# Layer with two feed-forward blocks around an S5 and SSD mixer

A Trainium2 kernel in Tile, and a series of changes to it. Each change is traced through the code, then its result is given.

The kernel runs a half-step feed-forward block, a mixer made of an S5 scan and four groups of a chunked SSD scan, a second feed-forward block and a final norm over 1024 prompt tokens and 8 × 4 sample tokens. Weights and activations are split into a high and a low F32R part, and `dense` forms each product from three TensorE matmuls into one PSUM bank per token block, 352 columns by default. After every unit of `dense`, `tick` serves two FIFO queues of deferred steps, queue 0 before queue 1, so that scan steps, norm steps and stores are issued between matmuls in a fixed program order. Intermediate rows travel through DRAM tiles such as `dC`, `dZ` and `dO`. Tile derives all waits from the accesses in the order in which the code issues them, so a read issued before its write is not ordered after it.

## The inputs

The reference program's inputs, by name, type and shape:

~~~text
x_prompt: float32 [1, 1024, 1024]
x_sample: float32 [8, 4, 1024]
state_s5_re: float32 [1, 8, 32, 64]
state_s5_im: float32 [1, 8, 32, 64]
state_ssd: float32 [1, 8, 24, 64, 128]
state_conv: float32 [1, 8, 3, 2560]
ffn1_norm: float32 [1, 1024]
ffn1_w_gate: float32 [1, 1024, 2816]
ffn1_w_up: float32 [1, 1024, 2816]
ffn1_w_down: float32 [1, 2816, 1024]
mix_norm: float32 [1, 1024]
w_in: float32 [1, 1024, 4632]
s5_lambda_re: float32 [1, 32, 64]
s5_lambda_im: float32 [1, 32, 64]
s5_log_step: float32 [1, 32]
s5_b_re: float32 [1, 32, 64, 16]
s5_b_im: float32 [1, 32, 64, 16]
s5_c_re: float32 [1, 32, 16, 64]
s5_c_im: float32 [1, 32, 16, 64]
s5_d: float32 [1, 32, 16]
s5_w_glu: float32 [1, 512, 512]
s5_b_glu: float32 [1, 512]
ssd_conv_w: float32 [1, 4, 2560]
ssd_conv_b: float32 [1, 2560]
ssd_dt_bias: float32 [1, 24]
ssd_a_log: float32 [1, 24]
ssd_d: float32 [1, 24]
ssd_norm: float32 [1, 1536]
w_out: float32 [1, 2048, 1024]
ffn2_norm: float32 [1, 1024]
ffn2_w_gate: float32 [1, 1024, 2816]
ffn2_w_up: float32 [1, 1024, 2816]
ffn2_w_down: float32 [1, 2816, 1024]
final_norm: float32 [1024]
~~~

## The kernel

This version passes the check below. Parts that the changes do not touch are left out, as marked.

~~~python
from collections import deque
from contextlib import ExitStack
import numpy as np
import concourse.bass as bass
import concourse.tile as tile
from concourse import mybir
F32 = mybir.dt.float32
F32R = mybir.dt.float32r
I32 = mybir.dt.int32
AF = mybir.ActivationFunctionType
ALU = mybir.AluOpType
PSUM = bass.MemoryType.PSUM
DRAM = bass.MemoryType.DRAM
T = 1056
TP = 1024
BW = 352
BLOCKS = [(0, BW), (BW, BW), (2 * BW, BW)]
KD = 8
NH = 22
G4 = 4
NG5 = 32
NPAIR = 16
EPS = 1e-6
RND = 12582912.0
ADD, SUB, MUL = ALU.add, ALU.subtract, ALU.mult
class Slots:
    def __init__(self, pool, n, shape, dt, name):
        self.free = [pool.tile(shape, dt, name=f"{name}{i}") for i in range(n)]
    def get(self):
        return self.free.pop(0)
    def put(self, *t):
        self.free.extend(t)
class Build:
    def __init__(self, tc, a, o):
        self.tc, self.nc, self.a, self.o = tc, tc.nc, a, o
        self.bg = [deque(), deque()]
        self.since = [0, 0]
    def tt(self, out, x, y, op, eng=None):
        (eng or self.nc.vector).tensor_tensor(out, x, y, op=op)
    def ts(self, out, x, s1, op0, s2=None, op1=None, eng=None):
        e = eng or self.nc.vector
        if s2 is None:
# ... lines 43 to 45 left out
    def stt(self, out, x, s, y, op0, op1):
        self.nc.vector.scalar_tensor_tensor(out, x, s, y, op0=op0, op1=op1)
    def act(self, out, x, f, **k):
        self.nc.scalar.activation(out, x, f, **k)
    def cmul(self, outr, outi, ar, ai, br, bi, t1, t2):
# ... lines 51 to 55 left out
        self.tt(outi, t1, t2, ADD)
    def later(self, gap, fn, q=0):
        self.bg[q].append((gap, fn))
    def tick(self):
        for q in range(2):
            self.since[q] += 1
            while self.bg[q] and self.since[q] >= self.bg[q][0][0]:
                _, fn = self.bg[q].popleft()
                self.since[q] = 0
                fn()
    def flush(self, q=0):
        while self.bg[q]:
            self.bg[q].popleft()[1]()
        self.since[q] = 0
    def bank(self):
        t = self.ring.popleft()
        self.ring.append(t)
        return t
    def abank(self):
        t = self.aring.popleft()
        self.aring.append(t)
        return t
    def w_pump(self):
        while True:
            did = False
            if self.wd < len(self.wseq) and self.wraw_free.free:
                ap, n = self.wseq[self.wd]
                t = self.wraw_free.get()
                self.nc.sync.dma_start(t[:, 0:n], ap)
                self.wraw[self.wd] = t
                self.wd += 1
                did = True
            if self.wp < self.wd and len(self.wsp_free.free) >= 2:
                i = self.wp
                n = self.wseq[i][1]
                raw, hi, lo = self.wraw.pop(i), self.wsp_free.get(), self.wsp_free.get()
                self.act(hi[:, 0:n], raw[:, 0:n], AF.Copy)
                self.tt(lo[:, 0:n], raw[:, 0:n], hi[:, 0:n].bitcast(F32), SUB)
                self.wt[i] = (hi, lo)
                self.wraw_free.put(raw)
                self.wp += 1
                did = True
            if not did:
                return
    def w_next(self):
        i = self.wi
        self.wi += 1
        self.w_pump()
        return i, self.wt[i]
    def w_done(self, i):
        self.wsp_free.put(*self.wt.pop(i))
    def dense(self, w, base, rhs, evac, kmajor=False, blocks=BLOCKS, M=128, step=None):
        nc = self.nc
        wh, wl = w
        K = len(rhs)
        step = M if step is None else step
        ps = {}
        def unit(k, b):
            c0, n = blocks[b]
            if k == 0:
                ps[b] = self.bank()
            p = ps[b][0:M, 0:n]
            kc = slice(base + k * step, base + k * step + M)
            xh, xl = rhs[k][0][:, c0:c0 + n], rhs[k][1][:, c0:c0 + n]
            nc.tensor.matmul(p, wh[:, kc], xh, start=(k == 0), stop=False)
            nc.tensor.matmul(p, wh[:, kc], xl, start=False, stop=False)
            nc.tensor.matmul(p, wl[:, kc], xh, start=False, stop=(k == K - 1))
            if k == K - 1:
                evac(b, c0, n, p)
            self.tick()
        if kmajor:
            for k in range(K):
                for b in range(len(blocks)):
                    unit(k, b)
        else:
            for b in range(len(blocks)):
                for k in range(K):
                    unit(k, b)
    def norm_tile(self, k, wcol, sq):
        x = self.x[k]
        hi, lo = self.xn[k]
        w = wcol[:, k:k + 1]
        self.act(hi, x, AF.Copy, scale=w)
        self.stt(lo, x, w, hi.bitcast(F32), MUL, SUB)
        if k == 0:
            self.act(self.acc, x, AF.Square)
        else:
            self.act(sq, x, AF.Square)
            self.tt(self.acc, self.acc, sq, ADD, self.nc.gpsimd)
    def rs_col(self, sums, n, y):
        nc = self.nc
        ps = self.abank()
        for c in range(9):
            m = min(128, T - c * 128)
            nc.tensor.matmul(ps[0:m, c:c + 1], sums[:, c * 128:c * 128 + m], self.ones[:, 0:1], start=True, stop=True)
        v, t = self.rv, self.rt
        nc.vector.memset(v, 1.0)
        self.ts(v[:, 0:8], ps[:, 0:8], 1.0 / n, MUL, EPS, ADD)
        self.ts(v[0:32, 8:9], ps[0:32, 8:9], 1.0 / n, MUL, EPS, ADD)
        self.act(t, v, AF.Sqrt)
        nc.vector.reciprocal(y, t)
        for _ in range(2):
            self.tt(t, y, y, MUL)
            self.tt(t, t, v, MUL)
            self.ts(t, t, -0.5, MUL, 1.5, ADD)
            self.tt(y, y, t, MUL)
    def rs_row(self, y, d):
        nc = self.nc
        ps = self.abank()
        nc.tensor.transpose(ps[0:9, 0:128], y, self.ident)
        nc.vector.tensor_copy(self.rr, ps[0:9, 0:128])
        nc.sync.dma_start(d, self.rr)
    def rs_load(self, d, dst):
        row = d.rearrange("a b -> (a b)")[0:T].rearrange("(o t) -> o t", o=1)
        self.nc.sync.dma_start(dst, row.broadcast_to([128, T]))
    def rs_steps(self, n, y, d, dst, gap0=14):
        self.later(gap0, lambda: self.rs_col(self.acc, n, y))
        self.later(3, lambda: self.rs_row(y, d))
        if dst is not None:
            self.later(0, lambda: self.rs_load(d, dst))
    def ffn(self, first, fin=None, last=None):
        nc = self.nc
        H = {}
        def gate_up(h):
            G = self.G
            i, w = self.w_next()
            def ev_gate(b, c0, n, p):
                c = slice(c0, c0 + n)
                g = self.tmp()
                self.tt(g[:, 0:n], p, self.rs[:, c], MUL)
                self.act(G[:, c], g[:, 0:n], AF.Silu)
                self.tt(G[:, c], G[:, c], self.rs[:, c], MUL, nc.gpsimd)
            self.dense(w, 0, self.xn, ev_gate, kmajor=(h == 0))
            self.w_done(i)
            i, w = self.w_next()
            hh, hl = self.H.get(), self.H.get()
            def ev_up(b, c0, n, p):
                c = slice(c0, c0 + n)
                g = self.tmp()
                self.tt(g[:, 0:n], p, G[:, c], MUL)
                self.act(hh[:, c], g[:, 0:n], AF.Copy)
                self.tt(hl[:, c], g[:, 0:n], hh[:, c].bitcast(F32), SUB)
            self.dense(w, 0, self.xn, ev_up)
            self.w_done(i)
            H[h] = (hh, hl)
        def down(hs):
            rhs = [H[h] for h in hs]
            for q in range(2):
                i, w = self.w_next()
                for mm in range(4):
                    m = q * 4 + mm
                    def ev(b, c0, n, p, m=m):
                        x = self.x[m][:, c0:c0 + n]
                        self.stt(x, p, 0.5, x, MUL, ADD)
                    self.dense(w, mm * 256, rhs, ev)
                    if fin and hs[-1] == NH - 1:
                        fin(m)
                self.w_done(i)
            for h in hs:
                self.H.put(*H.pop(h))
        for n in range(NH // 2):
            gate_up(2 * n)
            if n == 0 and first:
                first()
            if n:
                down([2 * n - 2, 2 * n - 1])
            gate_up(2 * n + 1)
        if last:
            last([H[NH - 2], H[NH - 1]])
        else:
            down([NH - 2, NH - 1])
    def tmp(self):
        t = self.tb.popleft()
        self.tb.append(t)
        return t
    def ffn_pool(self, st):
        P = st.enter_context(self.tc.tile_pool(name="ffn", bufs=1))
        self.H = Slots(P, 6, [128, T], F32R, "h")
        self.G = P.tile([128, T], F32, name="G")
        self.sq = P.tile([128, T], F32, name="sq")
        return P
    def build(self):
        tc, nc, a, o = self.tc, self.nc, self.a, self.o
        with ExitStack() as st:
            st.enter_context(tc.manual_schedule())
            P = st.enter_context(tc.tile_pool(name="all", bufs=1))
            self.D = st.enter_context(tc.tile_pool(name="dram", bufs=1, space=DRAM))
            pp = st.enter_context(tc.tile_pool(name="pp", bufs=1, space=PSUM))
            banks = [pp.tile([128, 512], F32, name=f"b{i}") for i in range(8)]
            self.ring, self.aring = deque(banks[0:6]), deque(banks[6:8])
            self.banks = banks
            xn = Slots(P, 16, [128, T], F32R, "xn")
            self.xn = [(xn.get(), xn.get()) for _ in range(KD)]
            self.x = [P.tile([128, T], F32, name=f"x{k}") for k in range(KD)]
            self.rs = P.tile([128, T], F32, name="rs")
            self.acc = P.tile([128, T], F32, name="acc")
            self.wraw_free = Slots(P, 2, [128, 1024], F32, "wr")
            self.wsp_free = Slots(P, 6, [128, 1024], F32R, "ws")
            self.tb = deque([P.tile([128, 384], F32, name=f"tb{i}") for i in range(3)])
            self.ident = P.tile([128, 128], F32, name="ident")
            self.ones = P.tile([128, 128], F32, name="ones")
            self.nrm = P.tile([128, 4, 8], F32, name="nrm")
            self.rv, self.rt = P.tile([128, 9], F32, name="rv"), P.tile([128, 9], F32, name="rt")
            self.ry, self.rr = P.tile([128, 9], F32, name="ry"), P.tile([9, 128], F32, name="rr")
            self.rsd = [self.D.tile([9, 128], F32, name=f"rsd{i}") for i in range(7)]
            self.r8, self.a4 = P.tile([128, NPAIR], F32, name="r8"), P.tile([128, 2, NPAIR], F32, name="a4")
            self.wseq, self.wd, self.wp, self.wi, self.wraw, self.wt = self.weights(), 0, 0, 0, {}, {}
            nc.scalar.dma_start(self.nrm, a["nrm"])
            for k in range(KD):
                nc.scalar.dma_start(self.x[k], a["x"][:, k, :])
            nc.vector.memset(self.ones, 1.0)
            nc.gpsimd.affine_select(self.ident, self.ones, pattern=[[-1, 128]], compare_op=ALU.is_equal, fill=0.0,
                                    base=0, channel_multiplier=1)
            with ExitStack() as ph:
                F = self.ffn_pool(ph)
                self.w_pump()
                for k in range(KD):
                    self.norm_tile(k, self.nrm[:, 0], self.sq)
                self.rs_steps(1024, self.ry, self.rsd[0], self.rs)
                self.ffn(lambda: self.s5_prep(F), lambda m: self.norm_tile(m, self.nrm[:, 1], self.sq))
                self.flush()
            self.mixer()
            with ExitStack() as ph:
                self.ffn_pool(ph)
                self.rs_steps(1024, self.ry, self.rsd[6], self.rs)
                self.ffn(None, None, self.final)
    def final(self, rhs):
        nc = self.nc
        ws = [self.w_next() for _ in range(2)]
        pend = []
        def finish(b):
            c0, n = BLOCKS[b]
            c = slice(c0, c0 + n)
            ps = self.abank()
            nc.tensor.matmul(ps[:, 0:n], self.ones, self.acc[:, c], start=True, stop=True)
            v, y, t = self.acc[:, c], self.rs[:, c], self.tmp()[:, 0:n]
            self.ts(v, ps[:, 0:n], 1.0 / 1024, MUL, EPS, ADD)
            self.act(y, v, AF.Abs_reciprocal_sqrt)
            for _ in range(2):
                self.tt(t, y, y, MUL)
                self.tt(t, t, v, MUL)
                self.ts(t, t, -0.5, MUL, 1.5, ADD)
                self.tt(y, y, t, MUL)
            for m in range(KD):
                x = self.x[m][:, c]
                self.tt(x, x, y, MUL, nc.gpsimd if m % 3 == 2 else nc.vector)
                nc.sync.dma_start(self.o["y"][:, m, c], x)
        for b in range(3):
            c0, n = BLOCKS[b]
            c = slice(c0, c0 + n)
            for m in range(KD):
                def ev(_, c0, n, p, m=m):
                    x = self.x[m][:, c]
                    self.stt(x, p, 0.5, x, MUL, ADD)
                    t = self.acc[:, c] if m == 0 else self.tmp()[:, 0:n]
                    self.act(t, x, AF.Square)
                    if m:
                        self.tt(self.acc[:, c], self.acc[:, c], t, ADD, nc.gpsimd)
                    self.act(x, x, AF.Copy, scale=self.nrm[:, 3, m:m + 1])
                self.dense(ws[m // 4][1], (m % 4) * 256, rhs, ev, blocks=[BLOCKS[b]])
            pend.append(b)
            if b:
                finish(pend.pop(0))
        finish(pend.pop(0))
        for i, _ in ws:
            self.w_done(i)
    def weights(self):
        a = self.a
        def ffn(f):
            gu, dn = a["gu" + f], a["dn" + f]
            s = []
            for n in range(NH // 2):
                s += [gu[2 * n, 0], gu[2 * n, 1]]
                if n:
                    s += [dn[n - 1, 0], dn[n - 1, 1]]
                s += [gu[2 * n + 1, 0], gu[2 * n + 1, 1]]
            return s + [dn[NH // 2 - 1, 0], dn[NH // 2 - 1, 1]]
# ... lines 333 to 339 left out
    def s5_prep(self, F):
        nc, a, D = self.nc, self.a, self.D
        L = self.later
        f = lambda name, *s, dt=F32: F.tile([128, *s], dt, name=name)
# ... lines 344 to 346 left out
        dsk = F.tile([16, NG5], F32, name="dsk")
# ... lines 348 to 354 left out
        kt = F.tile([16, 4, 240], F32, name="kt")
        kd = F.tile([16, 4, 16], F32, name="kd")
        e8 = f("e8", 2, NPAIR)
        tab = f("tab", 2, 2, 128)
        self.dV = D.tile([128, NPAIR, 2, 128], F32, name="dV")
        self.dW = D.tile([128, NPAIR, 2, 128], F32, name="dW")
        self.dT = D.tile([128, NG5, 128], F32, name="dT")
        self.dTab = D.tile([128, NPAIR, 2, 128], F32, name="dTab")
        tt, ts, stt = self.tt, self.ts, self.stt
        V = {}
        def new():
            return tiny.popleft()
        def free(*t):
            tiny.extend(t)
        def exp_(out, x):
# ... lines 370 to 383 left out
        self.i32 = f("i32", 16, dt=I32)
        def load():
            nc.sync.dma_start(par, a["s5p"])
            nc.sync.dma_start(dsk, a["s5d"])
            nc.gpsimd.memset(kt, 0.0)
# ... lines 389 to 471 left out
        def coef():
# ... lines 473 to 489 left out
            R, I = (t[:, :, None].broadcast_to(sh) for t in (fr, fi))
# ... lines 491 to 555 left out
        L(6, load)
        for fn in (mag, angle, quadrant, powers, coef):
            L(16, fn)
        for sl in range(8):
            for fn in (vees, kern, doubleus, turn):
                L(12, lambda fn=fn, sl=sl: fn(sl))
            for part in range(2):
                L(12, lambda sl=sl, part=part: table(sl, part))
    def unit(self, c, s, u1, u2):
        self.tt(u1, c, c, MUL)
        self.tt(u2, s, s, MUL)
        self.tt(u1, u1, u2, ADD)
        self.ts(u1, u1, -0.5, MUL, 1.5, ADD)
        self.tt(c, c, u1, MUL)
        self.tt(s, s, u1, MUL)
    def mixer(self):
        tc, nc, a, o, D = self.tc, self.nc, self.a, self.o, self.D
        L = self.later
        self.ring, self.aring = deque(self.banks[0:3]), deque(self.banks[3:8])
        self.dU = D.tile([128, NG5, 144], F32, name="dU")
        self.dY = D.tile([512, 8, 136], F32, name="dY")
        self.dC = D.tile([4, 5, 128, T], F32, name="dC")
        self.dZ = D.tile([4, 3, 128, T], F32, name="dZ")
        self.dO = D.tile([4, 3, 128, T], F32, name="dO")
        self.dA = D.tile([9, 24, 128], F32, name="dA")
        with ExitStack() as st:
            M = st.enter_context(tc.tile_pool(name="m1", bufs=1))
            f = lambda name, *s: M.tile([128, *s], F32, name=name)
            self.raw, self.cacc, self.csm = f("raw", 1152), f("cacc", 1083), f("csm", 32)
            cw, cb_ = f("cw", 20, 4), f("cb", 20)
            self.hist = deque(f(f"hist{i}", 8, 3) for i in range(2))
            self.cst = deque(f(f"cst{i}", 9, 3) for i in range(2))
            self.bglu, self.wn, self.dcol = f("bglu", 4), f("wn", 12), f("dcol", 12)
            self.dt, self.acum, self.dtd = f("dt", 9, 24), f("acum", 9, 24), f("dtd", 9, 24)
            self.cd, self.cds = f("cd", 8, 24), f("cds", 8, 24)
            self.cmask = f("cmask", 128)
            self.smask = M.tile([32, 32], F32, name="smask")
            self.bmask = M.tile([96, 8], F32, name="bmask")
            for t, n in ((cw, "cw"), (cb_, "cb"), (self.bglu, "bglu"), (self.wn, "wn"), (self.dcol, "dcol")):
                nc.sync.dma_start(t, a[n])
            nc.gpsimd.memset(self.raw, 0.0)
            def xbc(g, j):
                ti = 5 * g + j
                i, w = self.w_next()
                raw, ca = self.raw, self.cacc
                rb = raw[:, 1027:1083].rearrange("p (b q) -> p b q", q=7)
                hist, cst = self.hist[0], self.cst[0]
                self.hist.rotate(1)
                self.cst.rotate(1)
                nc.sync.dma_start(hist, a["hist"][:, ti])
                def ev(b, c0, n, p):
                    m = min(n, TP - c0)
                    self.tt(raw[:, 3 + c0:3 + c0 + m], p[:, 0:m], self.rs[:, c0:c0 + m], MUL)
                    if m < n:
                        v = lambda t: t.rearrange("p (b q) -> p b q", q=4)
                        self.tt(rb[:, :, 3:7], v(p[:, m:n]), v(self.rs[:, TP:T]), MUL)
                        nc.gpsimd.tensor_copy(rb[:, :, 0:3], hist)
                        nc.gpsimd.memset(raw[:, 0:3], 0.0)
                self.dense(w, 0, self.xn, ev)
                self.w_done(i)
                self.act(ca[:, 0:1080], raw[:, 0:1080], AF.Identity, scale=cw[:, ti, 0:1], bias=cb_[:, ti:ti + 1])
                def tap(k):
                    self.stt(ca[:, 0:1080], raw[:, k:1080 + k], cw[:, ti, k:k + 1], ca[:, 0:1080], MUL, ADD)
                def state():
                    nc.gpsimd.tensor_copy(cst[:, 0], raw[:, 1024:1027])
                    nc.gpsimd.tensor_copy(cst[:, 1:9], rb[:, :, 4:7])
                def out():
                    self.act(ca[:, 0:TP], ca[:, 0:TP], AF.Silu)
                    self.act(self.csm.rearrange("p (b l) -> p b l", l=4),
                             ca[:, 1027:1083].rearrange("p (b q) -> p b q", q=7)[:, :, 0:4], AF.Silu)
                    nc.scalar.dma_start(self.dC[g, j, :, 0:TP], ca[:, 0:TP])
                    nc.scalar.dma_start(self.dC[g, j, :, TP:T], self.csm)
                    nc.scalar.dma_start(o["conv"][:, ti], cst)
                L(1, lambda: (tap(1), state()), 1)
                L(2, lambda: tap(2), 1)
                L(2, lambda: tap(3), 1)
                L(2, out, 1)
            def zed(g, j):
                i, w = self.w_next()
                t = (self.raw, self.cacc)[j % 2][:, 0:T]
                def ev(b, c0, n, p):
                    self.tt(t[:, c0:c0 + n], p, self.rs[:, c0:c0 + n], MUL)
                def out():
                    self.act(t, t, AF.Silu)
                    nc.scalar.dma_start(self.dZ[g, j], t)
                self.dense(w, 0, self.xn, ev)
                self.w_done(i)
                L(2, out, 1)
            def group(g):
                for j in range(5):
                    xbc(g, j)
                for j in range(3):
                    zed(g, j)
            with ExitStack() as s5:
                S = s5.enter_context(tc.tile_pool(name="s5", bufs=1))
                us = self.raw.rearrange("p (s c) -> p s c", s=8)
                self.rs_steps(1024, self.ry, self.rsd[1], self.rs)
                for ft in range(4):
                    i, w = self.w_next()
                    def ev(b, c0, n, p):
                        m = min(n, TP - c0)
                        v = lambda t: t.rearrange("p (j s) -> p s j", s=8)
                        self.tt(us[:, :, 8 + c0 // 8:8 + (c0 + m) // 8], v(p[:, 0:m]), v(self.rs[:, c0:c0 + m]), MUL)
                        if m < n:
                            v = lambda t: t.rearrange("p (b l) -> p l b", l=4)
                            self.tt(us[:, 0:4, 0:8], v(p[:, m:n]), v(self.rs[:, TP:T]), MUL)
                            nc.gpsimd.tensor_copy(us[:, 4:8, 136:144], us[:, 0:4, 0:8])
                    self.dense(w, 0, self.xn, ev, kmajor=(ft == 0))
                    self.w_done(i)
                    for s in range(8):
                        d = self.dU[(7 - s) * 16:(8 - s) * 16, 8 * ft:8 * ft + 8].rearrange("h g c -> g h c")
                        nc.sync.dma_start(d, us[:, s])
                i, w = self.w_next()
                dtT = self.cacc
                def ev(b, c0, n, p):
                    nc.vector.tensor_copy(dtT[0:24, c0:c0 + n], p)
                self.dense(w, 0, self.xn, ev, M=24)
                self.w_done(i)
                self.ssd_prep(S, dtT)
                self.s5_steps(S)
                group(0)
                self.flush()
            with ExitStack() as sd:
                S = sd.enter_context(tc.tile_pool(name="ssd", bufs=1))
                self.ssd_tiles(S)
# ... lines 681 to 683 left out
                self.ssd_steps(3)
                for fn in self.tail:
                    L(8, fn)
                self.mix_out()
    def ssd_prep(self, S, dtT):
        nc, a, L = self.nc, self.a, self.later
        f = lambda name, *s: S.tile([128, *s], F32, name=name)
        row = f("dtrow", 48)
        x, e, t, s = f("sp_x", 9, 24), f("sp_e", 9, 24), f("sp_t", 9, 24), f("sp_s", 9, 24)
        tri = f("tri", 128)
        bsame = S.tile([32, 32], F32, name="bsame")
        trib = S.tile([32, 32], F32, name="trib")
        lam = S.tile([32, 8, 24], F32, name="lam")
        big = S.tile([24, T], F32, name="acT")
        fl = lambda t: t.rearrange("p c h -> p (c h)")
        dt, acum, dtd = self.dt, self.acum, self.dtd
        def first():
            nc.sync.dma_start(row, a["dtrow"].broadcast_to([128, 48]))
            ge, g = ALU.is_ge, nc.gpsimd
            g.affine_select(tri, self.ones, pattern=[[1, 128]], compare_op=ge, fill=0.0, base=0, channel_multiplier=-1)
            self.ts(self.cmask, tri, -1.0, ADD, 1e30, MUL)
            o32 = self.ones[0:32, 0:32].rearrange("p (b l) -> p b l", l=4)
            bs = bsame.rearrange("p (b l) -> p b l", l=4)
            g.affine_select(bs, o32, pattern=[[-4, 8], [0, 4]], compare_op=ge, fill=0.0, base=0, channel_multiplier=1)
            g.affine_select(bs, bs, pattern=[[4, 8], [0, 4]], compare_op=ge, fill=0.0, base=3, channel_multiplier=-1)
            for i in range(3):
                nc.vector.tensor_copy(self.bmask[32 * i:32 * i + 32], bs[:, :, 0])
            self.tt(trib, bsame, tri[0:32, 0:32], MUL)
            self.ts(self.smask, trib, -1.0, ADD, 1e30, MUL)
# ... lines 713 to 772 left out
    def s5_steps(self, S):
        nc, L, a, o = self.nc, self.later, self.a, self.o
        f = lambda name, *s: S.tile([128, *s], F32, name=name)
# ... lines 776 to 790 left out
        def load_turn(sl):
            nc.sync.dma_start(tb, self.dTab[:, 2 * sl:2 * sl + 2])
# ... lines 793 to 831 left out
        def out(sl):
            q = sl % 2
            ps = [self.abank(), self.abank()]
            for i in range(2):
                for e in range(2):
                    p = ps[e][:, 136 * i:136 * i + 136]
                    r = slice(64 * e, 64 * e + 64)
                    nc.tensor.matmul(p, t5[:, 2 * i + e], u[q][:, 2 * i + e, 0:136], start=True, stop=False)
                    nc.tensor.matmul(p, v5[r, i, 0], Sr[r, i], start=False, stop=False)
                    nc.tensor.matmul(p, v5[r, i, 1], Si[r, i], start=False, stop=True)
            for e in range(2):
                self.act(ysb.rearrange("p (i e) c -> p i e c", e=2)[:, :, e], ps[e][:, 0:272].rearrange("p (i c) -> p i c", i=2),
                         AF.Copy)
            for i in range(4):
                h = 64 * sl + 16 * i
                nc.scalar.dma_start(self.dY[h:h + 16].rearrange("h t c -> t h c"), ysb[:, i])
            if sl + 1 < 8:
                load_out(sl + 1)
            if sl + 2 < 8:
                load_in(sl + 2)
        def start():
# ... lines 853 to 859 left out
            load_out(0)
        def fin():
            nc.sync.dma_start(o["s5p"], sp)
            sh = [128, NPAIR, 8]
# ... lines 864 to 872 left out
        for sl in range(9):
# ... lines 874 to 877 left out
            if sl < 8:
                L(6, lambda sl=sl: rot(sl))
        L(2, fin)
    def ssd_tiles(self, S):
        f = lambda name, *s: S.tile([128, *s], F32, name=name)
        self.abc = f("abc", 6, 128)
        self.xb = deque(f(f"xb{i}", 5, 128) for i in range(3))
        self.zg = deque(f(f"zg{i}", 3, 128) for i in range(2))
        self.prod = deque((f(f"dec{i}", 6, 128), f(f"ce{i}", 6, 128), f(f"xd{i}", 384), f(f"xds{i}", 384), f(f"bt{i}", 128))
                          for i in range(2))
        self.hT, self.hS, self.yf = f("hT", 384), f("hS", 384), f("yf", 3, 128)
        self.h0 = deque(f(f"h0{i}", 384) for i in range(3))
        self.ces, self.ys, self.xs, self.zs = f("ces", 6, 32), f("ys", 3, 32), f("xsm", 3, 32), f("zsm", 3, 32)
        self.bst = S.tile([96, 128], F32R, name="bst")
        self.bm = [S.tile([96, 128], F32R, name=f"bm{i}") for i in range(2)]
        self.xst = S.tile([96, 384], F32R, name="xst")
        self.tail = []
    def ssd_steps(self, g):
        nc, L, o = self.nc, self.later, self.o
        h6 = slice(6 * g, 6 * g + 6)
        cur = {}
        v6 = lambda t: t[:, 0:384].rearrange("p (r q) -> p r q", q=64)
        def load(c):
            n = 32 if c == 8 else 128
            cs = slice(128 * c, 128 * c + n)
            x = self.xb[0]
            self.xb.rotate(-1)
            nc.sync.dma_start(x[:, :, 0:n], self.dC[g, :, :, cs].rearrange("j p c -> p j c"))
            nc.sync.dma_start(self.abc[:, :, 0:n], self.dA[c:c + 1, h6, 0:n].broadcast_to([128, 6, n]))
            cur[c] = (x,)
        def load_z(c):
            n = 32 if c == 8 else 128
            z = self.zs if c == 8 else self.zg[0]
            if c < 8:
                self.zg.rotate(1)
            nc.sync.dma_start(z, self.dZ[g, :, :, 128 * c:128 * c + n].rearrange("j p c -> p j c"))
            cur["z", c] = z
        def stage_a(c):
            n = 32 if c == 8 else 128
            ab, xb = self.abc, cur[c][0]
            dec, ce, xd, xds, bt = prod = self.prod[0]
            self.prod.rotate(1)
            cur[c] += (prod,)
            Bm, Cm = xb[:, 0, 0:n], xb[:, 1, 0:n]
            mask = self.cmask if n == 128 else self.smask
            dec = dec[0:n, :, 0:n]
            for r in range(6):
                self.stt(dec[:, r], ab[0:n, r, 0:n], self.acum[0:n, c, 6 * g + r:6 * g + r + 1], mask, SUB, ALU.min)
            self.act(dec, dec, AF.Exp)
            ce = ce[:, :, 0:n] if n == 128 else self.ces
            self.act(ce, ab[:, :, 0:n], AF.Exp)
            p1, p2 = self.abank(), self.abank()
            nc.tensor.matmul(p2[0:n, 128:128 + n], Bm, Cm, start=True, stop=True)
            nc.tensor.transpose(p2[0:n, 0:128], Bm, self.ident)
            for j in range(3):
                nc.tensor.transpose(p1[0:n, 128 * j:128 * j + 128], xb[:, 2 + j, 0:n], self.ident)
            sh = [n, 6, 64]
            self.tt(v6(xd[0:n]), v6(p1[0:n]), self.dt[0:n, c, h6, None].broadcast_to(sh), MUL)
            self.tt(v6(xds[0:n]), v6(p1[0:n]), self.dtd[0:n, c, h6, None].broadcast_to(sh), MUL)
            self.tt(dec, dec, p2[0:n, None, 128:128 + n].broadcast_to([n, 6, n]), MUL)
            self.act(bt[0:n], p2[0:n, 0:128], AF.Copy)
            self.tt(ce, ce, xb[:, 1:2, 0:n].broadcast_to([128, 6, n]), MUL, nc.gpsimd)
            if c == 8:
                B, X = self.bst, self.xst
                b, x = bt[0:32], xds[0:32]
                self.act(B[0:32], b, AF.Copy)
                self.act(B[32:64], b, AF.Copy)
                self.tt(B[64:96], b, B[0:32].bitcast(F32), SUB)
                self.act(X[0:32], x, AF.Copy)
                self.act(X[64:96], x, AF.Copy)
                self.tt(X[32:64], x, X[0:32].bitcast(F32), SUB)
                nc.gpsimd.tensor_copy(self.xs, xb[:, 2:5, 0:n])
        def y_done(c, n, x, z, p3, s):
            cs = slice(128 * c, 128 * c + n)
            y = self.yf[:, :, 0:n]
            for j in range(3):
                self.stt(y[:, j], x[:, j], self.dcol[:, 3 * g + j:3 * g + j + 1], p3[:, j], MUL, ADD)
            self.tt(y, y, z, MUL)
            self.act(s, y, AF.Square)
            nc.scalar.dma_start(self.dO[g, :, :, cs].rearrange("j p c -> p j c"), y)
            self.tt(s[:, 0], s[:, 0], s[:, 1], ADD, nc.gpsimd)
            self.tt(self.acc[:, cs], s[:, 0], s[:, 2], ADD, nc.gpsimd)
        def stage_b(c):
            xb, (dec, ce, xd, xds, bt) = cur.pop(c)
            z = cur.pop(("z", c))
            p3, p4 = self.abank(), self.abank()
            for j in range(3):
                for off in range(2 if c else 1):
                    for e in range(2):
                        out = p3[64 * e:64 * e + 64, 128 * j:128 * j + 128]
                        r = 2 * j + e
                        lhs, rhs = ((xd, dec), (self.hT, ce))[off]
                        nc.tensor.matmul(out, lhs[:, 64 * r:64 * r + 64], rhs[:, r], start=(off == 0), stop=(off == 1 or c == 0))
            nc.tensor.matmul(p4[:, 0:384], bt, xds, start=True, stop=True)
            if c == 0:
                nc.vector.tensor_copy(self.hT, p4[:, 0:384])
            else:
                self.tt(self.hT, self.hS, p4[:, 0:384], ADD)
            if c < 7:
                self.tt(v6(self.hS), v6(self.hT), self.cd[:, c + 1, h6, None].broadcast_to([128, 6, 64]), MUL, nc.gpsimd)
            y_done(c, 128, xb[:, 2:5], z, p3[:, 0:384].rearrange("p (j c) -> p j c", j=3), dec[:, 0:3])
            if c == 7:
                nc.sync.dma_start(o["ssdp"][g], self.hT)
        def sample_load(b):
            h0 = self.h0[0]
            self.h0.rotate(-1)
            nc.sync.dma_start(h0, self.a["h0"][g, :, b])
            cur["h", b] = h0
        def sample_b():
            _, (dec, ce, xd, xds, bt) = cur.pop(8)
            p3 = self.abank()
            for r in range(6):
                out = p3[64 * (r % 2):64 * (r % 2) + 64, 32 * (r // 2):32 * (r // 2) + 32]
                nc.tensor.matmul(out, xd[0:32, 64 * r:64 * r + 64], dec[0:32, r, 0:32], start=True, stop=True)
            nc.vector.tensor_copy(self.ys, p3[:, 0:96].rearrange("p (j c) -> p j c", j=3))
        def sample_m(b):
            self.ts(self.bm[b % 2], self.bst.bitcast(F32), self.bmask[:, b:b + 1], MUL)
        def sample_out(b):
            nc.scalar.dma_start(o["ssds"][g, :, b], cur.pop(("h", b)))
        def sample_h(b):
# ... lines 998 to 1002 left out
            for r in range(6):
                out = p[64 * (r % 2):64 * (r % 2) + 64, 384 + 4 * (r // 2):388 + 4 * (r // 2)]
                nc.tensor.matmul(out, h0[:, 64 * r:64 * r + 64], self.ces[:, r, 4 * b:4 * b + 4], start=True, stop=True)
            nc.tensor.matmul(p[:, 0:384], bm, self.xst, start=True, stop=True)
            self.tt(v6(h0), v6(h0), self.cds[:, b, h6, None].broadcast_to([128, 6, 64]), MUL, nc.gpsimd)
            y = self.ys[:, :, 4 * b:4 * b + 4]
            self.tt(y, y, p[:, 384:396].rearrange("p (j c) -> p j c", j=3), ADD)
            self.tt(h0, h0, p[:, 0:384], ADD)
            if b < 7:
                sample_m(b + 1)
        def sample_done():
            sample_out(7)
            y_done(8, 32, self.xs, self.zs, self.ys, self.xs)
        tail, self.tail = self.tail, [
            lambda: stage_b(7),
            lambda: self.rs_col(self.acc, 384, self.ry),
            lambda: self.rs_row(self.ry, self.rsd[2 + g]),
        ]
        L(1, lambda: load(8))
        for i in range(9):
            c = (i + 8) % 9
            L(6 if i else 12, lambda c=c: stage_a(c))
            if c != 7:
                L(0, lambda c=c: load((c + 1) % 9))
            if i == 0:
                for n, fn in enumerate(tail):
                    L(10 if n else 6, fn)
                L(0, lambda: (load_z(8), load_z(0), sample_load(0), sample_load(1), sample_m(0)))
            else:
                L(7, sample_b if i == 1 else lambda c=c: stage_b(c - 1))
                if c < 7:
                    L(0, lambda c=c: load_z(c + 1))
                L(6, lambda b=i - 1: sample_h(b))
        L(6, sample_done)
    def mix_out(self):
        nc = self.nc
        L = lambda gap, fn: self.later(gap, fn, 1)
        stage = [self.raw[:, 0:T], self.cacc[:, 0:T]]
        blocks = [(0, 384), (384, 384), (768, 288)]
        xn = self.xn
        R = {0: xn[0:3], "v": xn[3:7], "o5": [xn[7], *xn[0:3]], 1: xn[3:6], 2: xn[0:3], 3: xn[5:8]}
        def fetch(g, j, t):
            nc.sync.dma_start(t, self.dO[g, j])
        def split(g, j, t):
            hi, lo = R[g][j]
            w = self.wn[:, 3 * g + j:3 * g + j + 1]
            if g:
                self.tt(t, t, self.rs, MUL, nc.gpsimd)
            self.act(hi, t, AF.Copy, scale=w)
            self.stt(lo, t, w, hi.bitcast(F32), MUL, SUB)
# ... lines 1053 to 1057 left out
        def vfetch(k, t):
            y = self.dY[128 * k:128 * k + 128]
            nc.sync.dma_start(t[:, 0:TP].rearrange("p (s c) -> p s c", s=8), y[:, :, 8:136])
            nc.sync.dma_start(t[:, TP:T].rearrange("p (s c) -> p s c", s=4), y[:, 0:4, 0:8])
# ... lines 1062 to 1072 left out
                    def ev(b, c0, n, p, m=m):
                        s, v = self.tmp(), self.tmp()
                        self.act(s[:, 0:n], p, AF.Sigmoid, bias=self.bglu[:, m:m + 1])
                        vh, vl = V[m]
                        self.tt(v[:, 0:n], vh[:, c0:c0 + n].bitcast(F32), vl[:, c0:c0 + n].bitcast(F32), ADD)
                        self.tt(s[:, 0:n], s[:, 0:n], v[:, 0:n], MUL)
                        e = min(n, TP - c0)
                        parts = [(s[:, 0:e].rearrange("p (s j) -> p s j", j=128),
                                  lambda t: t[:, 0:TP].rearrange("p (j s) -> p s j", s=8)[:, c0 // 128:(c0 + e) // 128])]
                        if e < n:
                            parts.append((s[:, e:n].rearrange("p (l b) -> p l b", b=8),
                                          lambda t: t[:, TP:T].rearrange("p (b l) -> p l b", l=4)))
                        hi, lo = O5[m]
                        for x, view in parts:
                            self.act(view(hi), x, AF.Copy)
                            self.tt(view(lo), x, view(hi).bitcast(F32), SUB)
                    self.dense(w, mm * 512, V, ev, blocks=blocks)
                self.w_done(i)
        def project(rhs, done=None, kmajor=False, scaled=False):
            K = len(rhs)
            for q in range(4):
                i, w = self.w_next()
                for mm in range(2):
                    m = 2 * q + mm
                    def ev(b, c0, n, p, m=m):
                        x = self.x[m][:, c0:c0 + n]
                        if scaled:
                            t = self.tmp()[:, 0:n]
                            self.tt(t, p, self.rs[:, c0:c0 + n], MUL)
                            self.tt(x, x, t, ADD, nc.gpsimd)
                        else:
                            self.tt(x, x, p, ADD)
                    self.dense(w, mm * K * 128, rhs, ev, kmajor=kmajor and m == 0)
                    if done:
                        done(m)
                self.w_done(i)
        self.flush(1)
        self.rs_load(self.rsd[2], self.rs)
        fetch(0, 0, stage[1])
        fetch(0, 1, stage[0])
        split(0, 0, stage[1])
        fetch(0, 2, stage[1])
        split(0, 1, stage[0])
        split(0, 2, stage[1])
        for k in range(4):
            L(3 if k < 2 else 8, lambda k=k: vfetch(k, stage[k % 2]))
            if k:
                L(6, lambda k=k: vsplit(k - 1, stage[(k - 1) % 2]))
        L(8, lambda: vsplit(3, stage[1]))
        project(R[0], kmajor=True, scaled=True)
        self.flush(1)
        glu()
        load_steps(1, 12)
        project(R["o5"], kmajor=True)
        self.flush(1)
        load_steps(2, 12)
        project(R[1])
        self.flush(1)
        self.flush(0)
        load_steps(3, 12)
        project(R[2])
        self.flush(1)
        def done(m):
            if m < 5:
                self.norm_tile(m, self.nrm[:, 2], self.raw[:, 0:T])
# ... lines 1138 to 1140 left out
def _tiles(w, k):
    K, N = w.shape
    return w.reshape(k, 128, N // 128, 128).transpose(2, 1, 0, 3).reshape(N // 128, 128, K)
def _group(w, k, m):
    return w.reshape(k, 128, 8 // m, m, 128).transpose(2, 1, 3, 0, 4).reshape(8 // m, 128, m * k * 128)
def _cols(v):
    return v.reshape(-1, 128).T
# ... lines 1148 to 1191 left out
_OUTS = {"y": [128, 8, T], "s5p": [128, 2, 16], "s5s": [128, 2, 16, 8], "ssdp": [4, 128, 384], "ssds": [4, 128, 8, 384],
# ... lines 1193 to 1205 left out
def _trace(nc, arrays):
    ins = {k[3:]: nc.dram_tensor(k, v.shape, mybir.dt.from_np(v.dtype), kind="ExternalInput").ap() for k, v in arrays.items()}
    outs = {k: nc.dram_tensor("out_" + k, s, F32, kind="ExternalOutput").ap() for k, s in _OUTS.items()}
# ... lines 1209 to 1219 left out
~~~

## The check

Each version is built for the chip and then run in the instruction-level simulator with its race detector on. The run must end, and the outputs must be finite and agree with the reference within bounds. A version can fail by a data race (a PSUM bank conflict among them), a semaphore race, a deadlock, NaN or inf, wrong values, a read of memory that it has not written, or a refusal by the build. The simulator fills memory that was never written with NaN and refuses most reads of bytes that still belong to an earlier tile. Tile gives a tile its slot at its first write; tiles of one tag take their slots in the order in which the code first writes them, while other ready work may be reordered; a deadlock over slots is found when the kernel is built.

## Change 1, to the kernel above

~~~diff
--- before.py
+++ after.py
@@ -1018,7 +1018,7 @@
             lambda: self.rs_col(self.acc, 384, self.ry),
             lambda: self.rs_row(self.ry, self.rsd[2 + g]),
         ]
-        L(1, lambda: load(8))
+        L(1, lambda: (load(8), load_z(8)))
         for i in range(9):
             c = (i + 8) % 9
             L(6 if i else 12, lambda c=c: stage_a(c))
~~~

The change adds load_z(8) to the step that runs load(8) at the start of ssd_steps, and leaves the later load_z(8) in place. Two things are to be checked: whether every dZ[g, j] has been stored by the queue-1 out steps of zed before the added load_z(8) reads it, and whether zs is no longer needed by the preceding group's sample_done when it is overwritten.

`zed(g, j)` appends its store with `L(2, out, 1)` after its `dense` has returned. For j = 0 and 1 the 24 ticks of the next projection issue it. For j = 2 the group ends: after `group(0)` comes `self.flush()`, whose default `q=0` drains queue 0, sets `since[0]` to 0 and leaves that `out` in `bg[1]`. The step `L(1, lambda: (load(8), load_z(8)))` then heads queue 0. At the next tick `for q in range(2)` serves queue 0 first; `since[0]` is 1, the gap is met, and columns 1024 to 1055 of `dZ[0]` are read. Only then does the tick reach queue 1 and issue `out`. Tile has no earlier write of plane 2 to wait on, so the load takes in unwritten DRAM, which is NaN.

`zs` is read by `sample_done`, the last step queued by the preceding call of `ssd_steps`. Queue 0 is FIFO, so that read comes before the overwrite, and this place holds.

On a chip the retained later `load_z(8)` would refill `zs` before its reader; the simulator refuses the early load.

Verdict: it produces NaN or inf.

Result: the version produced NaN or inf.

~~~text
NonfiniteError: dZ_6790 has 4096 nan elements, 33.33333333333333%
~~~

## Change 2, to the kernel above

~~~diff
--- before.py
+++ after.py
@@ -277,6 +277,7 @@
             self.mixer()
             with ExitStack() as ph:
                 self.ffn_pool(ph)
+                self.ring, self.aring = deque(self.banks[0:6]), deque(self.banks[6:8])
                 self.rs_steps(1024, self.ry, self.rsd[6], self.rs)
                 self.ffn(None, None, self.final)
     def final(self, rhs):
@@ -571,7 +572,7 @@
     def mixer(self):
         tc, nc, a, o, D = self.tc, self.nc, self.a, self.o, self.D
         L = self.later
-        self.ring, self.aring = deque(self.banks[0:3]), deque(self.banks[3:8])
+        self.ring, self.aring = deque(self.banks[0:4]), deque(self.banks[4:8])
         self.dU = D.tile([128, NG5, 144], F32, name="dU")
         self.dY = D.tile([512, 8, 136], F32, name="dY")
         self.dC = D.tile([4, 5, 128, T], F32, name="dC")
@@ -610,7 +611,6 @@
                         v = lambda t: t.rearrange("p (b q) -> p b q", q=4)
                         self.tt(rb[:, :, 3:7], v(p[:, m:n]), v(self.rs[:, TP:T]), MUL)
                         nc.gpsimd.tensor_copy(rb[:, :, 0:3], hist)
-                        nc.gpsimd.memset(raw[:, 0:3], 0.0)
                 self.dense(w, 0, self.xn, ev)
                 self.w_done(i)
                 self.act(ca[:, 0:1080], raw[:, 0:1080], AF.Identity, scale=cw[:, ti, 0:1], bias=cb_[:, ti:ti + 1])
~~~

The change splits the PSUM banks four and four in mixer, restores six and two for the last ffn, and drops the memset of raw[:, 0:3] from xbc. Two things are to be checked: whether no bank from the four-bank aring is handed out again before its last reader is issued, and whether raw[:, 0:3] is zero whenever xbc's activation and taps read it.

`rs_col`, `rs_row`, `sample_b` and `finish` take one bank from `aring`; `stage_a`, `stage_b` and S5's `out` take two. Each issues the matmuls and the reads of its banks within the same call, such as `y_done` for `p3` and the `hT` update for `p4`. With four banks in rotation a bank returns after three others, past its readers, and Tile makes the next matmul wait for them. `dense` holds at most three of the four banks in `ring`. This place holds.

`us` is `raw` seen as 8 rows of 144 columns. `nc.gpsimd.memset(self.raw, 0.0)` precedes the S5 projections, whose `ev` writes `us[:, 0:4, 0:8]`; its row 0 is `raw[:, 0:8]`. So `xbc(0, 0)` finds sample values in `raw[:, 0:3]`, and its own `ev` writes from column 3 on. `zed(g, 0)` and `zed(g, 2)` later write `raw[:, 0:T]`, so the next group finds Silu results there.

Token t lies at column 3 + t and its taps read columns t to t + 3. Tokens 0, 1 and 2 therefore convolve leftovers in place of zeros, and the wrong rows pass through `dC` into `y`.

Verdict: it gives wrong values.

Result: the version gave wrong values.

~~~text
output 0 (1, 1024, 1024): relative error 2.258e-02 (under 2e-2 is asked for); farthest at (0, 0, 144): 1.2315753698349 for -0.5723490715026855
output 1 (8, 4, 1024): relative error 1.145e-06 (under 2e-2 is asked for); farthest at (6, 1, 916): -0.5824460983276367 for -0.5824528336524963
output 2 (1, 1, 32, 64): relative error 6.081e-06 (under 2e-2 is asked for); farthest at (0, 0, 15, 46): -0.047577109187841415 for -0.04758114740252495
output 3 (1, 1, 32, 64): relative error 5.957e-06 (under 2e-2 is asked for); farthest at (0, 0, 15, 46): -0.05240977928042412 for -0.05240589380264282
output 4 (1, 1, 24, 64, 128): relative error 2.022e-05 (under 2e-2 is asked for); farthest at (0, 0, 9, 35, 42): 0.061658162623643875 for 0.06157941371202469
[cut]
~~~

## Change 3, to the kernel above

~~~diff
--- before.py
+++ after.py
@@ -632,15 +632,13 @@
                 L(2, out, 1)
             def zed(g, j):
                 i, w = self.w_next()
-                t = (self.raw, self.cacc)[j % 2][:, 0:T]
                 def ev(b, c0, n, p):
-                    self.tt(t[:, c0:c0 + n], p, self.rs[:, c0:c0 + n], MUL)
-                def out():
+                    t = self.tmp()[:, 0:n]
+                    self.tt(t, p, self.rs[:, c0:c0 + n], MUL)
                     self.act(t, t, AF.Silu)
-                    nc.scalar.dma_start(self.dZ[g, j], t)
+                    nc.scalar.dma_start(self.dZ[g, j, :, c0:c0 + n], t)
                 self.dense(w, 0, self.xn, ev)
                 self.w_done(i)
-                L(2, out, 1)
             def group(g):
                 for j in range(5):
                     xbc(g, j)
~~~

The change makes zed scale, activate and store each block at once through a tmp buffer, in place of collecting whole rows in raw or cacc and storing them later from queue 1. Two things are to be checked: whether each buffer of tb stays intact until its store to dZ has read it, and whether the block stores fill all of dZ[g, j] before load_z reads it.

`tb` holds three buffers, and `zed`'s `ev` takes one for each of the three blocks, so a buffer returns at the same block of the next `zed`, at least 24 units later. Within `ev` VectorE writes `t`, ScalarE applies Silu in place, and `nc.scalar.dma_start` reads `t`. The next write of that buffer is issued after this store, and Tile gives it a wait on the store's completion. `xbc`'s `ev` takes no `tmp`. Each buffer stays intact until it is stored.

`BLOCKS` starts at 0, 352 and 704 with 352 columns each, so the three slices `c0:c0 + n` cover all 1056 columns of `dZ[g, j]`. `ev` runs inside `dense`, before that unit's `tick`, whereas `out` waited in queue 1 until after `dense`. Every store thus moves earlier in issue order, so each `load_z` that followed the old store follows the new ones.

`dZ` is a tile, so the load waits for the stores; the Trainium skill (DMA: Bandwidth & Descriptors) names the full completion semaphore as the order between such transfers. `raw` and `cacc` merely lose a writer.

Verdict: it passes the check.

Result: the version passed the check.

## Change 4, to the kernel above

~~~diff
--- before.py
+++ after.py
@@ -75,7 +75,7 @@
         t = self.aring.popleft()
         self.aring.append(t)
         return t
-    def w_pump(self):
+    def w_pump(self, limit=1 << 30):
         while True:
             did = False
             if self.wd < len(self.wseq) and self.wraw_free.free:
@@ -85,7 +85,7 @@
                 self.wraw[self.wd] = t
                 self.wd += 1
                 did = True
-            if self.wp < self.wd and len(self.wsp_free.free) >= 2:
+            if self.wp < min(self.wd, limit) and len(self.wsp_free.free) >= 2:
                 i = self.wp
                 n = self.wseq[i][1]
                 raw, hi, lo = self.wraw.pop(i), self.wsp_free.get(), self.wsp_free.get()
@@ -131,17 +131,38 @@
             for b in range(len(blocks)):
                 for k in range(K):
                     unit(k, b)
+    def pair(self, rhs, jobs):
+        nc = self.nc
+        ps = [[self.bank() for _ in BLOCKS] for _ in jobs]
+        K = len(rhs)
+        for k in range(K):
+            kc = slice(128 * k, 128 * k + 128)
+            for ((wh, wl), evac), p in zip(jobs, ps):
+                for b, (c0, n) in enumerate(BLOCKS):
+                    xh, xl = rhs[k][0][:, c0:c0 + n], rhs[k][1][:, c0:c0 + n]
+                    q = p[b][:, 0:n]
+                    nc.tensor.matmul(q, wh[:, kc], xh, start=(k == 0), stop=False)
+                    nc.tensor.matmul(q, wh[:, kc], xl, start=False, stop=False)
+                    nc.tensor.matmul(q, wl[:, kc], xh, start=False, stop=(k == K - 1))
+                    if k == K - 1:
+                        evac(b, c0, n, q)
+                    self.tick()
     def norm_tile(self, k, wcol, sq):
+        self.norm_split(k, wcol)
+        self.norm_sum(k, sq, self.nc.gpsimd)
+    def norm_split(self, k, wcol):
         x = self.x[k]
         hi, lo = self.xn[k]
         w = wcol[:, k:k + 1]
         self.act(hi, x, AF.Copy, scale=w)
         self.stt(lo, x, w, hi.bitcast(F32), MUL, SUB)
+    def norm_sum(self, k, sq, eng):
+        x = self.x[k]
         if k == 0:
             self.act(self.acc, x, AF.Square)
         else:
             self.act(sq, x, AF.Square)
-            self.tt(self.acc, self.acc, sq, ADD, self.nc.gpsimd)
+            self.tt(self.acc, self.acc, sq, ADD, eng)
     def rs_col(self, sums, n, y):
         nc = self.nc
         ps = self.abank()
@@ -168,14 +189,31 @@
     def rs_load(self, d, dst):
         row = d.rearrange("a b -> (a b)")[0:T].rearrange("(o t) -> o t", o=1)
         self.nc.sync.dma_start(dst, row.broadcast_to([128, T]))
-    def rs_steps(self, n, y, d, dst, gap0=14):
-        self.later(gap0, lambda: self.rs_col(self.acc, n, y))
-        self.later(3, lambda: self.rs_row(y, d))
-        if dst is not None:
-            self.later(0, lambda: self.rs_load(d, dst))
-    def ffn(self, first, fin=None, last=None):
+    def rs_steps(self, d):
+        self.later(1, lambda: self.rs_col(self.acc, 1024, self.ry))
+        self.later(6, lambda: self.rs_row(self.ry, d))
+        self.later(0, lambda: self.rs_load(d, self.rs))
+    def ffn(self, rsd, first, fin=None, last=None):
         nc = self.nc
         H = {}
+        def gate_up0():
+            G, U = self.G, self.sq
+            (i, w), (j, v) = self.w_next(), self.w_next()
+            self.pair(self.xn, [(w, lambda b, c0, n, p: self.act(G[:, c0:c0 + n], p, AF.Copy)),
+                                (v, lambda b, c0, n, p: nc.vector.tensor_copy(U[:, c0:c0 + n], p))])
+            self.w_done(i)
+            self.w_done(j)
+            hh, hl = H[0] = (self.H.get(), self.H.get())
+            def silu():
+                self.tt(G, G, self.rs, MUL)
+                self.act(G, G, AF.Silu)
+                self.tt(U, U, self.rs, MUL, nc.gpsimd)
+            def prod():
+                self.tt(G, G, U, MUL)
+                self.act(hh, G, AF.Copy)
+                self.tt(hl, G, hh.bitcast(F32), SUB)
+            self.rs_steps(rsd)
+            return silu, prod
         def gate_up(h):
             G = self.G
             i, w = self.w_next()
@@ -185,8 +223,11 @@
                 self.tt(g[:, 0:n], p, self.rs[:, c], MUL)
                 self.act(G[:, c], g[:, 0:n], AF.Silu)
                 self.tt(G[:, c], G[:, c], self.rs[:, c], MUL, nc.gpsimd)
-            self.dense(w, 0, self.xn, ev_gate, kmajor=(h == 0))
+            self.dense(w, 0, self.xn, ev_gate)
             self.w_done(i)
+            if h == 1:
+                for fn in fix:
+                    self.later(4, fn)
             i, w = self.w_next()
             hh, hl = self.H.get(), self.H.get()
             def ev_up(b, c0, n, p):
@@ -213,8 +254,10 @@
                 self.w_done(i)
             for h in hs:
                 self.H.put(*H.pop(h))
+        fix = gate_up0()
         for n in range(NH // 2):
-            gate_up(2 * n)
+            if n:
+                gate_up(2 * n)
             if n == 0 and first:
                 first()
             if n:
@@ -268,17 +311,18 @@
                                     base=0, channel_multiplier=1)
             with ExitStack() as ph:
                 F = self.ffn_pool(ph)
-                self.w_pump()
+                self.w_pump(2)
                 for k in range(KD):
-                    self.norm_tile(k, self.nrm[:, 0], self.sq)
-                self.rs_steps(1024, self.ry, self.rsd[0], self.rs)
-                self.ffn(lambda: self.s5_prep(F), lambda m: self.norm_tile(m, self.nrm[:, 1], self.sq))
+                    self.norm_split(k, self.nrm[:, 0])
+                for k in range(KD):
+                    self.norm_sum(k, (self.sq, self.G)[k % 2], nc.vector)
+                self.ffn(self.rsd[0], lambda: self.s5_prep(F), lambda m: self.norm_tile(m, self.nrm[:, 1], self.sq))
                 self.flush()
             self.mixer()
             with ExitStack() as ph:
                 self.ffn_pool(ph)
-                self.rs_steps(1024, self.ry, self.rsd[6], self.rs)
-                self.ffn(None, None, self.final)
+                self.ring, self.aring = deque(self.banks[0:6]), deque(self.banks[6:8])
+                self.ffn(self.rsd[6], None, None, self.final)
     def final(self, rhs):
         nc = self.nc
         ws = [self.w_next() for _ in range(2)]
@@ -649,7 +693,7 @@
             with ExitStack() as s5:
                 S = s5.enter_context(tc.tile_pool(name="s5", bufs=1))
                 us = self.raw.rearrange("p (s c) -> p s c", s=8)
-                self.rs_steps(1024, self.ry, self.rsd[1], self.rs)
+                self.rs_steps(self.rsd[1])
                 for ft in range(4):
                     i, w = self.w_next()
                     def ev(b, c0, n, p):
~~~

The change computes the first gate and up products together in pair, postpones their scaling to silu and prod on queue 0, and reworks the norm steps. Two things are to be checked: whether G holds the first gate sums when silu reads it and gate_up(1)'s values when ev_up reads it, and whether prod, queued behind s5_prep's steps, writes H[0] before down([0, 1]) reads it.

`pair` copies the first gate sums into `G`. `gate_up(1)` then runs `ev_gate` for all three blocks, which rewrites all 1056 columns of `G`, and only after that `dense` does it reach `self.later(4, fn)`. `silu` can no longer find the first gate sums. `ev_up` of `gate_up(1)` still finds its own values, because `silu` waits far down queue 0. The lost sums would surface only as wrong numbers in the outputs.

`first()` runs before `gate_up(1)`, so `silu` and `prod` stand behind `s5_prep`'s steps, whose printed gaps are 6 + 5 · 16 + 8 · 6 · 12 = 662 ticks. From `first()` to `down([0, 1])` there are 48 units in `gate_up(1)` and 48 in `gate_up(2)`, that is 96 ticks. In these, queue 0 issues `rs_col` at tick 1, `rs_row` and `rs_load` at 7, `load` at 13, and `mag` to `coef` at 29 to 93.

`prod` alone writes `hh` and `hl` of `H[0]`. The first matmul of `down([0, 1])` takes `rhs[0][0]`, which is `hh`, a slot no instruction has written. This read stops the run, ahead of any comparison.

Verdict: it reads memory that it has not written, or goes out of bounds.

Result: the version read memory that it had not written, or went out of bounds.

~~~text
RuntimeError: Attempt to read data for sbuf tensor h0_140 (id: 52) accessed memory that's uninitialized
~~~

## Change 5, on top of change 3

~~~diff
--- before.py
+++ after.py
@@ -251,7 +251,7 @@
             self.acc = P.tile([128, T], F32, name="acc")
             self.wraw_free = Slots(P, 2, [128, 1024], F32, "wr")
             self.wsp_free = Slots(P, 6, [128, 1024], F32R, "ws")
-            self.tb = deque([P.tile([128, 384], F32, name=f"tb{i}") for i in range(3)])
+            self.tb = deque([P.tile([128, 384], F32, name=f"tb{i}") for i in range(4)])
             self.ident = P.tile([128, 128], F32, name="ident")
             self.ones = P.tile([128, 128], F32, name="ones")
             self.nrm = P.tile([128, 4, 8], F32, name="nrm")
@@ -642,6 +642,10 @@
             def group(g):
                 for j in range(5):
                     xbc(g, j)
+                if g == 3:
+                    self.flush(1)
+                    for j, t in enumerate((self.raw[:, 0:T], self.cacc[:, 0:T])):
+                        nc.sync.dma_start(t, self.dO[0, j])
                 for j in range(3):
                     zed(g, j)
             with ExitStack() as s5:
@@ -669,6 +673,7 @@
                     nc.vector.tensor_copy(dtT[0:24, c0:c0 + n], p)
                 self.dense(w, 0, self.xn, ev, M=24)
                 self.w_done(i)
+                nc.gpsimd.memset(self.raw[:, 0:3], 0.0)
                 self.ssd_prep(S, dtT)
                 self.s5_steps(S)
                 group(0)
@@ -883,7 +888,7 @@
         self.zg = deque(f(f"zg{i}", 3, 128) for i in range(2))
         self.prod = deque((f(f"dec{i}", 6, 128), f(f"ce{i}", 6, 128), f(f"xd{i}", 384), f(f"xds{i}", 384), f(f"bt{i}", 128))
                           for i in range(2))
-        self.hT, self.hS, self.yf = f("hT", 384), f("hS", 384), f("yf", 3, 128)
+        self.hT, self.yf = f("hT", 384), f("yf", 3, 128)
         self.h0 = deque(f(f"h0{i}", 384) for i in range(3))
         self.ces, self.ys, self.xs, self.zs = f("ces", 6, 32), f("ys", 3, 32), f("xsm", 3, 32), f("zsm", 3, 32)
         self.bst = S.tile([96, 128], F32R, name="bst")
@@ -970,9 +975,8 @@
             if c == 0:
                 nc.vector.tensor_copy(self.hT, p4[:, 0:384])
             else:
-                self.tt(self.hT, self.hS, p4[:, 0:384], ADD)
-            if c < 7:
-                self.tt(v6(self.hS), v6(self.hT), self.cd[:, c + 1, h6, None].broadcast_to([128, 6, 64]), MUL, nc.gpsimd)
+                self.tt(v6(self.hT), v6(self.hT), self.cd[:, c, h6, None].broadcast_to([128, 6, 64]), MUL, nc.gpsimd)
+                self.tt(self.hT, self.hT, p4[:, 0:384], ADD)
             y_done(c, 128, xb[:, 2:5], z, p3[:, 0:384].rearrange("p (j c) -> p j c", j=3), dec[:, 0:3])
             if c == 7:
                 nc.sync.dma_start(o["ssdp"][g], self.hT)
@@ -1016,7 +1020,7 @@
             lambda: self.rs_col(self.acc, 384, self.ry),
             lambda: self.rs_row(self.ry, self.rsd[2 + g]),
         ]
-        L(1, lambda: load(8))
+        L(1, lambda: (load(8), load_z(8)))
         for i in range(9):
             c = (i + 8) % 9
             L(6 if i else 12, lambda c=c: stage_a(c))
@@ -1025,7 +1029,7 @@
             if i == 0:
                 for n, fn in enumerate(tail):
                     L(10 if n else 6, fn)
-                L(0, lambda: (load_z(8), load_z(0), sample_load(0), sample_load(1), sample_m(0)))
+                L(0, lambda: (load_z(0), sample_load(0), sample_load(1), sample_m(0)))
             else:
                 L(7, sample_b if i == 1 else lambda c=c: stage_b(c - 1))
                 if c < 7:
@@ -1104,14 +1108,11 @@
                     if done:
                         done(m)
                 self.w_done(i)
-        self.flush(1)
+        split(0, 0, stage[0])
         self.rs_load(self.rsd[2], self.rs)
-        fetch(0, 0, stage[1])
-        fetch(0, 1, stage[0])
-        split(0, 0, stage[1])
-        fetch(0, 2, stage[1])
-        split(0, 1, stage[0])
-        split(0, 2, stage[1])
+        fetch(0, 2, stage[0])
+        split(0, 1, stage[1])
+        split(0, 2, stage[0])
         for k in range(4):
             L(3 if k < 2 else 8, lambda k=k: vfetch(k, stage[k % 2]))
             if k:
~~~

The change enlarges tb, updates hT in place without hS, loads zs earlier, clears raw[:, 0:3] once more, and fetches two dO[0] tiles into raw and cacc during group(3). Two things are to be checked: whether dO[0] is complete at those fetches and raw and cacc stay untouched until split, and whether stage_b's matmuls read hT before its scaling by the cd column of that chunk.

`dO[0]` is stored by `y_done`: from `stage_b(0)` to `stage_b(6)` and `sample_done` in `ssd_steps(0)`, and from `stage_b(7)`, which `self.tail` carries into `ssd_steps(1)`. Queue 0 is FIFO. The gaps of `ssd_steps(0)` sum to 1 + 12 + 8 · 19 + 6 = 171, and the tail's first entry stands 1 + 12 + 6 = 19 ticks into `ssd_steps(1)`. A group gives 8 · 24 = 192 ticks, and the fetches stand another 120 ticks into `group(3)`. All nine chunk stores are issued before, and Tile makes the fetches wait. `self.flush(1)` has issued `xbc`'s taps and stores; `zed` writes `tmp` buffers and queues nothing, so `raw` and `cacc` keep their rows until `split(0, 0, stage[0])` and `split(0, 1, stage[1])`.

`stage_b` issues the matmuls on `self.hT` before GpSimd scales `hT`, so Tile holds that write behind the TensorE reads; the addition of `p4` follows. The factor `self.cd[:, c, h6, None]`, for c = 1 to 7, is the one `hS` received a chunk earlier as `c + 1`. At c = 0 no matmul reads `hT`, and a copy sets it. The recurrence is unchanged. The early `load_z(8)` is issued after `zed`'s stores, which now lie inside `dense`, and after the preceding `sample_done` in queue 0.

Verdict: it passes the check.

Result: the version passed the check.

## Change 6, to the kernel above

~~~diff
--- before.py
+++ after.py
@@ -75,7 +75,7 @@
         t = self.aring.popleft()
         self.aring.append(t)
         return t
-    def w_pump(self):
+    def w_pump(self, limit=1 << 30):
         while True:
             did = False
             if self.wd < len(self.wseq) and self.wraw_free.free:
@@ -85,7 +85,7 @@
                 self.wraw[self.wd] = t
                 self.wd += 1
                 did = True
-            if self.wp < self.wd and len(self.wsp_free.free) >= 2:
+            if self.wp < min(self.wd, limit) and len(self.wsp_free.free) >= 2:
                 i = self.wp
                 n = self.wseq[i][1]
                 raw, hi, lo = self.wraw.pop(i), self.wsp_free.get(), self.wsp_free.get()
@@ -131,17 +131,38 @@
             for b in range(len(blocks)):
                 for k in range(K):
                     unit(k, b)
+    def pair(self, rhs, jobs):
+        nc = self.nc
+        ps = [[self.bank() for _ in BLOCKS] for _ in jobs]
+        K = len(rhs)
+        for k in range(K):
+            kc = slice(128 * k, 128 * k + 128)
+            for ((wh, wl), evac), p in zip(jobs, ps):
+                for b, (c0, n) in enumerate(BLOCKS):
+                    xh, xl = rhs[k][0][:, c0:c0 + n], rhs[k][1][:, c0:c0 + n]
+                    q = p[b][:, 0:n]
+                    nc.tensor.matmul(q, wh[:, kc], xh, start=(k == 0), stop=False)
+                    nc.tensor.matmul(q, wh[:, kc], xl, start=False, stop=False)
+                    nc.tensor.matmul(q, wl[:, kc], xh, start=False, stop=(k == K - 1))
+                    if k == K - 1:
+                        evac(b, c0, n, q)
+                    self.tick()
     def norm_tile(self, k, wcol, sq):
+        self.norm_split(k, wcol)
+        self.norm_sum(k, sq, self.nc.gpsimd)
+    def norm_split(self, k, wcol):
         x = self.x[k]
         hi, lo = self.xn[k]
         w = wcol[:, k:k + 1]
         self.act(hi, x, AF.Copy, scale=w)
         self.stt(lo, x, w, hi.bitcast(F32), MUL, SUB)
+    def norm_sum(self, k, sq, eng):
+        x = self.x[k]
         if k == 0:
             self.act(self.acc, x, AF.Square)
         else:
             self.act(sq, x, AF.Square)
-            self.tt(self.acc, self.acc, sq, ADD, self.nc.gpsimd)
+            self.tt(self.acc, self.acc, sq, ADD, eng)
     def rs_col(self, sums, n, y):
         nc = self.nc
         ps = self.abank()
@@ -168,14 +189,31 @@
     def rs_load(self, d, dst):
         row = d.rearrange("a b -> (a b)")[0:T].rearrange("(o t) -> o t", o=1)
         self.nc.sync.dma_start(dst, row.broadcast_to([128, T]))
-    def rs_steps(self, n, y, d, dst, gap0=14):
-        self.later(gap0, lambda: self.rs_col(self.acc, n, y))
-        self.later(3, lambda: self.rs_row(y, d))
-        if dst is not None:
-            self.later(0, lambda: self.rs_load(d, dst))
-    def ffn(self, first, fin=None, last=None):
+    def rs_steps(self, d):
+        self.later(1, lambda: self.rs_col(self.acc, 1024, self.ry))
+        self.later(6, lambda: self.rs_row(self.ry, d))
+        self.later(0, lambda: self.rs_load(d, self.rs))
+    def ffn(self, rsd, first, fin=None, last=None):
         nc = self.nc
         H = {}
+        def gate_up0():
+            G, U = self.G, self.sq
+            (i, w), (j, v) = self.w_next(), self.w_next()
+            self.pair(self.xn, [(w, lambda b, c0, n, p: self.act(G[:, c0:c0 + n], p, AF.Copy)),
+                                (v, lambda b, c0, n, p: nc.vector.tensor_copy(U[:, c0:c0 + n], p))])
+            self.w_done(i)
+            self.w_done(j)
+            hh, hl = H[0] = (self.H.get(), self.H.get())
+            def silu():
+                self.tt(G, G, self.rs, MUL)
+                self.act(G, G, AF.Silu)
+                self.tt(U, U, self.rs, MUL, nc.gpsimd)
+            def prod():
+                self.tt(G, G, U, MUL)
+                self.act(hh, G, AF.Copy)
+                self.tt(hl, G, hh.bitcast(F32), SUB)
+            self.rs_steps(rsd)
+            return silu, prod
         def gate_up(h):
             G = self.G
             i, w = self.w_next()
@@ -185,8 +223,11 @@
                 self.tt(g[:, 0:n], p, self.rs[:, c], MUL)
                 self.act(G[:, c], g[:, 0:n], AF.Silu)
                 self.tt(G[:, c], G[:, c], self.rs[:, c], MUL, nc.gpsimd)
-            self.dense(w, 0, self.xn, ev_gate, kmajor=(h == 0))
+            self.dense(w, 0, self.xn, ev_gate)
             self.w_done(i)
+            if h == 1:
+                for fn in fix:
+                    self.later(4, fn, 1)
             i, w = self.w_next()
             hh, hl = self.H.get(), self.H.get()
             def ev_up(b, c0, n, p):
@@ -213,8 +254,10 @@
                 self.w_done(i)
             for h in hs:
                 self.H.put(*H.pop(h))
+        fix = gate_up0()
         for n in range(NH // 2):
-            gate_up(2 * n)
+            if n:
+                gate_up(2 * n)
             if n == 0 and first:
                 first()
             if n:
@@ -268,17 +311,18 @@
                                     base=0, channel_multiplier=1)
             with ExitStack() as ph:
                 F = self.ffn_pool(ph)
-                self.w_pump()
+                self.w_pump(2)
                 for k in range(KD):
-                    self.norm_tile(k, self.nrm[:, 0], self.sq)
-                self.rs_steps(1024, self.ry, self.rsd[0], self.rs)
-                self.ffn(lambda: self.s5_prep(F), lambda m: self.norm_tile(m, self.nrm[:, 1], self.sq))
+                    self.norm_split(k, self.nrm[:, 0])
+                for k in range(KD):
+                    self.norm_sum(k, (self.sq, self.G)[k % 2], nc.vector)
+                self.ffn(self.rsd[0], lambda: self.s5_prep(F), lambda m: self.norm_tile(m, self.nrm[:, 1], self.sq))
                 self.flush()
             self.mixer()
             with ExitStack() as ph:
                 self.ffn_pool(ph)
-                self.rs_steps(1024, self.ry, self.rsd[6], self.rs)
-                self.ffn(None, None, self.final)
+                self.ring, self.aring = deque(self.banks[0:6]), deque(self.banks[6:8])
+                self.ffn(self.rsd[6], None, None, self.final)
     def final(self, rhs):
         nc = self.nc
         ws = [self.w_next() for _ in range(2)]
@@ -649,7 +693,7 @@
             with ExitStack() as s5:
                 S = s5.enter_context(tc.tile_pool(name="s5", bufs=1))
                 us = self.raw.rearrange("p (s c) -> p s c", s=8)
-                self.rs_steps(1024, self.ry, self.rsd[1], self.rs)
+                self.rs_steps(self.rsd[1])
                 for ft in range(4):
                     i, w = self.w_next()
                     def ev(b, c0, n, p):
~~~

The change computes the first gate and up products together in pair, postpones their scaling to silu and prod on queue 1, and reworks the norm steps. Two things are to be checked: whether prod writes H[0] before down([0, 1]) reads it, and whether G holds the first gate sums when silu reads it and gate_up(1)'s own values when ev_up reads it.

`fix` is queued on queue 1 after the gate `dense` of `gate_up(1)`. Queue 1 has been empty, so `since[1]` is far above 4: `silu` runs at the first tick of the up `dense`, and `prod` four ticks later, at the fifth. `down([0, 1])` begins after the 24 units of that `dense` and the 48 of `gate_up(2)`. `H[0]` is therefore written 67 ticks before it is read, and the order at this place holds.

`G` receives the first gate sums from `pair`. Then `ev_gate` of `gate_up(1)` runs at units 8, 16 and 24 of its `dense`, and each call overwrites 352 columns of `G` with `gate_up(1)`'s activated gate. All 1056 columns are gone before `self.later(4, fn, 1)` is reached. `silu` thus scales and activates `gate_up(1)`'s values a second time, and `prod` multiplies them by `U`, the first up sums: `H[0]` is built from the wrong gate.

`ev_up` of `gate_up(1)` first reads `G` at unit 8, after seven ticks, when `silu` and `prod` have both rewritten it in place. `H[1]` is wrong too. Every access is ordered and written, so only the values suffer, in both feed-forward blocks.

Verdict: it gives wrong values.

Result: the version gave wrong values.

~~~text
output 0 (1, 1024, 1024): relative error 1.513e-01 (under 2e-2 is asked for); farthest at (0, 904, 892): -1.1287188529968262 for -0.043675489723682404
output 1 (8, 4, 1024): relative error 1.445e-01 (under 2e-2 is asked for); farthest at (6, 0, 29): -1.2458778619766235 for -0.5955439805984497
output 2 (1, 1, 32, 64): relative error 1.023e-01 (under 2e-2 is asked for); farthest at (0, 0, 18, 3): 0.05779489874839783 for 0.003403592389076948
output 3 (1, 1, 32, 64): relative error 1.112e-01 (under 2e-2 is asked for); farthest at (0, 0, 18, 1): 0.18852148950099945 for 0.11483969539403915
output 4 (1, 1, 24, 64, 128): relative error 1.700e-01 (under 2e-2 is asked for); farthest at (0, 0, 7, 21, 16): 0.7536250352859497 for 1.0735516548156738
[cut]
~~~
